# Re-homing the FFN/final gain, the gather buffers and the seventh slot's down weights within SBUF, with the down load moved into the mixer phase

A Trainium2 kernel in raw Bass, reviewed for correctness before it was run.

## The reference

~~~python
import math
import jax, jax.numpy as jnp
from jax import lax
import numpy as np
D_MODEL = 1024
BATCH = 1
SEQ = 512
DEPTH = 1
CHUNK = 64
N_META = 16
D_CONV = D_MODEL // 4
CONV_WIDTH = 31
N_Q_HEADS = 8
N_KV_HEADS = 2
HEAD_DIM = 64
D_ATTN = N_Q_HEADS * HEAD_DIM
D_KV = N_KV_HEADS * HEAD_DIM
WINDOW = 128
N_PREV_CHUNKS = WINDOW // CHUNK - 1
N_HGRN_HEADS = 4
HGRN_DIM = 64
D_HGRN = N_HGRN_HEADS * HGRN_DIM
D_MIX = D_CONV + D_ATTN + D_HGRN
IN_SPLITS = (2 * D_CONV, D_ATTN, D_KV, D_KV, D_HGRN, D_HGRN, D_HGRN, D_HGRN)
D_IN_PROJ = 2 * D_CONV + D_ATTN + 2 * D_KV + 4 * D_HGRN
N_GROUPS = 4
EXPERTS_PER_GROUP = 8
N_EXPERTS = N_GROUPS * EXPERTS_PER_GROUP
TOP_K = 2
D_EXPERT = D_MODEL // 4
EPS = 1e-6
kernel_name = "hymba_chunked_conv_swa_hgrn2_hmoe"
def _rmsnorm(x, g):
    xf = x.astype(jnp.float32)
    y = xf * lax.rsqrt(jnp.mean(xf * xf, axis=-1, keepdims=True) + EPS)
    return (y * g.astype(jnp.float32)).astype(x.dtype)
def _split_cols(u):
    pts = [int(p) for p in np.cumsum(np.array(IN_SPLITS))[:-1]]
    return jnp.split(u, pts, axis=-1)
def _alibi_slopes(n_heads):
    return jnp.exp2(-8.0 * (jnp.arange(n_heads, dtype=jnp.float32) + 1.0) / n_heads)
def _conformer_conv(u, dw_w, dw_b, ln_g, ln_b):
    a, gate = jnp.split(u, 2, axis=-1)
    h = a * jax.nn.sigmoid(gate)
    h = lax.conv_general_dilated(
        h, dw_w[:, None, :].astype(h.dtype), window_strides=(1,),
        padding=[(CONV_WIDTH - 1, 0)],
        dimension_numbers=('NWC', 'WIO', 'NWC'), feature_group_count=D_CONV)
    hf = (h + dw_b).astype(jnp.float32)
    mu = jnp.mean(hf, axis=-1, keepdims=True)
    var = jnp.mean(jnp.square(hf - mu), axis=-1, keepdims=True)
    hf = (hf - mu) * lax.rsqrt(var + EPS) * ln_g.astype(jnp.float32) + ln_b.astype(jnp.float32)
    return jax.nn.silu(hf).astype(u.dtype)
def _sink_attention(q, k, v, bias, valid, sinks):
    s = jnp.einsum('...ikgd,...jkd->...kgij', q, k).astype(jnp.float32) * (HEAD_DIM ** -0.5)
    s = jnp.where(valid, s + bias, -jnp.inf)
    sink = jnp.broadcast_to(sinks.astype(jnp.float32)[:, :, None, None], s.shape[:-1] + (1,))
    p = jax.nn.softmax(jnp.concatenate([s, sink], axis=-1), axis=-1)[..., :-1]
    return jnp.einsum('...kgij,...jkd->...ikgd', p.astype(v.dtype), v)
def _swa_mixer(q, k, v, sinks):
    B, L, _ = q.shape
    G = N_Q_HEADS // N_KV_HEADS
    q = q.reshape(B, L, N_KV_HEADS, G, HEAD_DIM)
    k = k.reshape(B, L, N_KV_HEADS, HEAD_DIM)
    v = v.reshape(B, L, N_KV_HEADS, HEAD_DIM)
    slopes = _alibi_slopes(N_Q_HEADS).reshape(N_KV_HEADS, G)
    sinks = sinks.reshape(N_KV_HEADS, G)
    qm, km, vm = q[:, :N_META], k[:, :N_META], v[:, :N_META]
    pm = jnp.arange(N_META)
    dist_m = jnp.abs(pm[:, None] - pm[None, :]).astype(jnp.float32)
    out_m = _sink_attention(qm, km, vm, -slopes[:, :, None, None] * dist_m, True, sinks)
    nc = (L - N_META) // CHUNK
    qr = q[:, N_META:].reshape(B, nc, CHUNK, N_KV_HEADS, G, HEAD_DIM)
    kr = k[:, N_META:].reshape(B, nc, CHUNK, N_KV_HEADS, HEAD_DIM)
    vr = v[:, N_META:].reshape(B, nc, CHUNK, N_KV_HEADS, HEAD_DIM)
    def shift(a, p):
        return jnp.pad(a, ((0, 0), (p, 0), (0, 0), (0, 0), (0, 0)))[:, :nc]
    prevs = list(range(N_PREV_CHUNKS, 0, -1))
    kb = jnp.concatenate([jnp.broadcast_to(km[:, None], (B, nc, N_META, N_KV_HEADS, HEAD_DIM))]
                         + [shift(kr, p) for p in prevs] + [kr], axis=2)
    vb = jnp.concatenate([jnp.broadcast_to(vm[:, None], (B, nc, N_META, N_KV_HEADS, HEAD_DIM))]
                         + [shift(vr, p) for p in prevs] + [vr], axis=2)
    c = jnp.arange(nc)[:, None]
    j = jnp.arange(CHUNK)[None, :]
    qpos = N_META + c * CHUNK + j
    kpos = jnp.concatenate([jnp.broadcast_to(pm[None], (nc, N_META))]
                           + [N_META + (c - p) * CHUNK + j for p in prevs] + [qpos], axis=1)
    kvalid = jnp.concatenate([jnp.ones((nc, N_META), bool)]
                             + [jnp.broadcast_to(c >= p, (nc, CHUNK)) for p in prevs]
                             + [jnp.ones((nc, CHUNK), bool)], axis=1)
    dist = jnp.abs(qpos[:, :, None] - kpos[:, None, :]).astype(jnp.float32)
    bias = -slopes[None, :, :, None, None] * dist[:, None, None]
    out_r = _sink_attention(qr, kb, vb, bias, kvalid[:, None, None, None, :], sinks)
    return jnp.concatenate([out_m.reshape(B, N_META, D_ATTN),
                            out_r.reshape(B, nc * CHUNK, D_ATTN)], axis=1)
def _hgrn2_chunk_step(S, inp):
    q, k, v, g = inp
    b = jnp.cumsum(g, axis=2)
    causal = jnp.tril(jnp.ones((CHUNK, CHUNK), bool))[:, :, None]
    decay = jnp.exp(jnp.where(causal, b[:, :, :, None, :] - b[:, :, None, :, :], -jnp.inf))
    A = jnp.einsum('bhtd,bhsd,bhtsd->bhts', q, k, decay)
    o = jnp.einsum('bhtd,bhde->bhte', q * jnp.exp(b), S) + jnp.einsum('bhts,bhse->bhte', A, v)
    b_last = b[:, :, -1:, :]
    S_new = jnp.exp(b_last[:, :, 0])[..., None] * S + jnp.einsum('bhsd,bhse->bhde', k * jnp.exp(b_last - b), v)
    return S_new, o
def _hgrn2_mixer(q, f_logit, i_in, g_out, lb, norm_g):
    B, L, _ = q.shape
    H, dk = N_HGRN_HEADS, HGRN_DIM
    f32 = jnp.float32
    qf = jax.nn.silu(q.astype(f32))
    z = f_logit.astype(f32)
    log_f = jnp.logaddexp(jnp.log(lb), jnp.log1p(-lb) + jax.nn.log_sigmoid(z))
    kf = (1.0 - lb) * jax.nn.sigmoid(-z)
    vf = i_in.astype(f32)
    pad = (-L) % CHUNK
    n = (L + pad) // CHUNK
    def to_chunks(a):
        a = jnp.pad(a, ((0, 0), (pad, 0), (0, 0)))
        return a.reshape(B, n, CHUNK, H, dk).transpose(1, 0, 3, 2, 4)
    S0 = jnp.zeros((B, H, dk, dk), f32)
    _, o = lax.scan(_hgrn2_chunk_step, S0, (to_chunks(qf), to_chunks(kf), to_chunks(vf), to_chunks(log_f)))
    o = o.transpose(1, 0, 3, 2, 4).reshape(B, n * CHUNK, H, dk)[:, pad:]
    o = o * lax.rsqrt(jnp.mean(o * o, axis=-1, keepdims=True) + EPS) * norm_g.astype(f32).reshape(H, dk)
    o = o.reshape(B, L, D_HGRN) * jax.nn.silu(g_out.astype(f32))
    return o.astype(q.dtype)
def _hier_moe(h, w_rg, b_rg, w_re, b_re, w_gate, w_up, w_down):
    B, L, D = h.shape
    f32 = jnp.float32
    x = h.reshape(-1, D)
    N = x.shape[0]
    p_group = jax.nn.softmax((x @ w_rg).astype(f32) + b_rg.astype(f32), axis=-1)
    g_w, g_idx = lax.top_k(p_group, 1)
    e_logits = ((x @ w_re).astype(f32) + b_re.astype(f32)).reshape(N, N_GROUPS, EXPERTS_PER_GROUP)
    e_logits = jnp.take_along_axis(
        e_logits, jnp.broadcast_to(g_idx[:, :, None], (N, 1, EXPERTS_PER_GROUP)), axis=1)[:, 0]
    p_exp = jax.nn.softmax(e_logits, axis=-1)
    e_w, e_idx = lax.top_k(p_exp, TOP_K)
    e_w = e_w / jnp.sum(e_w, axis=-1, keepdims=True)
    comb = jnp.sum(jax.nn.one_hot(e_idx, EXPERTS_PER_GROUP, dtype=f32) * e_w[..., None], axis=1) * g_w
    comb = jax.nn.one_hot(g_idx[:, 0], N_GROUPS, dtype=f32)[:, :, None] * comb[:, None, :]
    wg = w_gate.reshape(N_GROUPS, EXPERTS_PER_GROUP, D, D_EXPERT)
    wu = w_up.reshape(N_GROUPS, EXPERTS_PER_GROUP, D, D_EXPERT)
    wd = w_down.reshape(N_GROUPS, EXPERTS_PER_GROUP, D_EXPERT, D)
    y = jnp.zeros((N, D), f32)
    for grp in range(N_GROUPS):
        act = jax.nn.silu(jnp.einsum('nd,edf->nef', x, wg[grp])) * jnp.einsum('nd,edf->nef', x, wu[grp])
        act = act * comb[:, grp, :, None].astype(act.dtype)
        y = y + jnp.einsum('nef,efd->nd', act, wd[grp]).astype(f32)
    return y.reshape(B, L, D).astype(h.dtype)
def setup_inputs(seed: int = 0) -> dict:
    key = jax.random.key(seed)
    ks = jax.random.split(key, 24)
    def n(k, shape, scale):
        return scale * jax.random.normal(k, shape, jnp.float32)
    return {
        "x": n(ks[0], (BATCH, SEQ, D_MODEL), 1.0),
        "meta_tokens": n(ks[1], (N_META, D_MODEL), 1.0),
        "mix_norm": 1.0 + n(ks[2], (DEPTH, D_MODEL), 0.02),
        "w_in": n(ks[3], (DEPTH, D_MODEL, D_IN_PROJ), D_MODEL ** -0.5),
        "conv_dw_w": n(ks[4], (DEPTH, CONV_WIDTH, D_CONV), CONV_WIDTH ** -0.5),
        "conv_dw_b": n(ks[5], (DEPTH, D_CONV), 0.02),
        "conv_ln_g": 1.0 + n(ks[6], (DEPTH, D_CONV), 0.02),
        "conv_ln_b": n(ks[7], (DEPTH, D_CONV), 0.02),
        "attn_sinks": n(ks[8], (DEPTH, N_Q_HEADS), 0.5),
        "hgrn_lb_logits": n(ks[9], (DEPTH, D_HGRN), 0.5),
        "hgrn_norm_g": 1.0 + n(ks[10], (DEPTH, D_HGRN), 0.02),
        "w_out": n(ks[11], (DEPTH, D_MIX, D_MODEL), D_MIX ** -0.5),
        "ffn_norm": 1.0 + n(ks[12], (DEPTH, D_MODEL), 0.02),
        "w_router_group": n(ks[13], (DEPTH, D_MODEL, N_GROUPS), D_MODEL ** -0.5),
        "b_router_group": n(ks[14], (DEPTH, N_GROUPS), 0.01),
        "w_router_expert": n(ks[15], (DEPTH, D_MODEL, N_EXPERTS), D_MODEL ** -0.5),
        "b_router_expert": n(ks[16], (DEPTH, N_EXPERTS), 0.01),
        "w_exp_gate": n(ks[17], (DEPTH, N_EXPERTS, D_MODEL, D_EXPERT), D_MODEL ** -0.5),
        "w_exp_up": n(ks[18], (DEPTH, N_EXPERTS, D_MODEL, D_EXPERT), D_MODEL ** -0.5),
        "w_exp_down": n(ks[19], (DEPTH, N_EXPERTS, D_EXPERT, D_MODEL), D_EXPERT ** -0.5),
        "final_norm": 1.0 + n(ks[20], (D_MODEL,), 0.02),
    }
def reference(x, meta_tokens, mix_norm, w_in, conv_dw_w, conv_dw_b, conv_ln_g, conv_ln_b,
              attn_sinks, hgrn_lb_logits, hgrn_norm_g, w_out, ffn_norm, w_router_group,
              b_router_group, w_router_expert, b_router_expert, w_exp_gate, w_exp_up,
              w_exp_down, final_norm):
    B = x.shape[0]
    h_res = jnp.concatenate([jnp.broadcast_to(meta_tokens[None].astype(x.dtype), (B, N_META, D_MODEL)), x], axis=1)
    lbs = jnp.cumsum(jax.nn.softmax(hgrn_lb_logits.astype(jnp.float32), axis=0), axis=0)
    lbs = lbs - lbs[0]
    for l in range(DEPTH):
        h = _rmsnorm(h_res, mix_norm[l])
        u = h @ w_in[l]
        u_conv, q_a, k_a, v_a, q_h, f_h, i_h, g_h = _split_cols(u)
        y_conv = _conformer_conv(u_conv, conv_dw_w[l], conv_dw_b[l], conv_ln_g[l], conv_ln_b[l])
        y_attn = _swa_mixer(q_a, k_a, v_a, attn_sinks[l])
        y_hgrn = _hgrn2_mixer(q_h, f_h, i_h, g_h, lbs[l], hgrn_norm_g[l])
        h_res = h_res + jnp.concatenate([y_conv, y_attn, y_hgrn], axis=-1) @ w_out[l]
        h_res = h_res + _hier_moe(_rmsnorm(h_res, ffn_norm[l]), w_router_group[l], b_router_group[l],
                                  w_router_expert[l], b_router_expert[l], w_exp_gate[l],
                                  w_exp_up[l], w_exp_down[l])
    return _rmsnorm(h_res, final_norm)[:, N_META:]
_drawn_inputs = setup_inputs
def setup_inputs(seed=0):
    import zlib
    import numpy as np
    out = dict(_drawn_inputs(seed))
    spreads = {}
    factors = {'conv_ln_g': 9.369,
     'conv_ln_b': 3.949,
     'attn_sinks': 15.319,
     'hgrn_norm_g': 11.845,
     'b_router_group': 11.442,
     'b_router_expert': 12.745,
     'final_norm': 8.67,
     'ffn_norm': 2.673}
    for name, (base, spread) in spreads.items():
        noise = np.random.default_rng([zlib.crc32(name.encode()), seed]).standard_normal(out[name].shape)
        drawn = base * np.exp(spread * noise) if base else spread * noise
        out[name] = __import__('jax').numpy.asarray(drawn.astype(out[name].dtype))
    for name, factor in factors.items():
        out[name] = (out[name] * factor).astype(out[name].dtype)
    return out
~~~

## The kernel before

This version passed the check below.

Parts that the change does not touch are left out, as marked.

~~~python
import numpy as np
import concourse.bass as bass
from concourse import mybir
from collections import namedtuple
from contextlib import ExitStack
F32 = mybir.dt.float32
I32 = mybir.dt.int32
U32 = mybir.dt.uint32
ALU = mybir.AluOpType
ACT = mybir.ActivationFunctionType
AX = mybir.AxisListType.X
P = 128
D = 1024
KT = D // P
SEQ = 512
NT = SEQ // P
META = 16
CHUNK = 64
NC_ = SEQ // CHUNK
TAPS = 31
HD = 64
NQ, NKV = 8, 2
NE, NG, EPG = 32, 4, 8
DE = 256
EPS = 1e-6
LEVELS = (32, 16, 8, 4, 2, 1)
BC = 64
XS = 2
RING = 7
SLOTS = 4
HELD = RING - SLOTS
HEAVY, MID = 4, 10
AT_MID = RING + HEAVY
AT_LIGHT = AT_MID + MID - HELD
LIGHT = NE - AT_LIGHT
MID_COL = HEAVY
LIGHT_COL = MID_COL + MID // 2
MID_LESS = 2 * (AT_MID - HELD) - 4 * MID_COL - AT_LIGHT + 4 * LIGHT_COL
HEAVY_LESS = 2 * RING + 2 * MID_COL - AT_MID + HELD
assert MID_LESS == AT_LIGHT
ET = NT - 1
EARLY = SLOTS // 2
AT_REST = LIGHT_COL + -(-LIGHT // 4)
AT_REST += AT_REST % 2
REST = (range(0, SLOTS),)
COLUMNS = AT_REST + len(REST)
MORE = NE
NCOL = COLUMNS + MORE
ROWS_A, ROWS_B = 64, 32
# ... lines 50 to 62 left out
PLAN = rows_plan()
AT_ONCE = 3
ORDER = [(0, 0), (0, 1), (1, 0), (1, 1), (2, 0), (1, 2), (1, 3), (2, 1)]
ORDER += [(i, n) for i in range(AT_ONCE, len(PLAN)) for n in range(len(PLAN[i][2]))]
assert sorted(ORDER) == [(i, n) for i, c in enumerate(PLAN) for n in range(len(c[2]))]
USE = []
# ... lines 69 to 73 left out
BLOCKS = []
# ... lines 75 to 77 left out
LAST_OF = [max(n for n, k in enumerate(BLOCKS) if k.s == s) for s in range(NE)]
END_OF = [max(n for n, k in enumerate(BLOCKS) if k.i == i) for i in range(len(PLAN))]
AHEAD = 4
TURNED_IN = {1: 1, 3: 2}
TURNED_IN.update({END_OF[i - 1]: i for i in range(AT_ONCE, len(PLAN))})
assert all(b < min(n for n, k in enumerate(BLOCKS) if k.i == i) and (i < 2 or b > END_OF[i - 2]) for b, i in TURNED_IN.items())
KIND = [k for k, _, _ in PLAN]
LAST = len(PLAN) - 1
LAST_ROWS = max(row + size for _, row, size in PLAN[LAST][2])
OWN = len(BLOCKS) - len(PLAN[LAST][2])
MIX_AT = 18
GAIN_AT = 32
GAIN_AFTER = min(i for i, n in enumerate(END_OF) if n >= MIX_AT + NT)
GATHERED = [i for i, k in enumerate(KIND) if k != "picked"]
PICKED = KIND.index("picked")
# ... lines 93 to 96 left out
FROM_END = slice(1, 3)
assert PLAN[PICKED][1] % 2 == 0
FAR = 8192
NEG = -1.0e30
C_A, C_GATE, C_Q, C_K, C_V = 0, 256, 512, 1024, 1152
C_HQ, C_HF, C_HI, C_HG = 1280, 1536, 1792, 2048
D_IN = 2304
K_ID = 0
K_ONE = K_ID + P
K_EPS = K_ONE + P
K_FIRST = K_EPS + 1
K_TRI = K_FIRST
K_MEAN = K_TRI + P
K_HEAD = K_MEAN + P
K_RESET = K_HEAD + P
K_MASK = K_RESET + SEQ
K_DIST = K_MASK + (len(LEVELS) + 1) * CHUNK
DW = CHUNK + META + P
K_IOTA = K_DIST + NT * DW
K_TOK = K_IOTA + P
K_KEY = K_TOK + NT
K_KEYC = K_KEY + NE
K_ALL = K_KEYC + 1
K_DEAD = K_MASK
FAST = ("a", "hq", "hf", "hg", "q0", "q1")
P1, P6, P5, P2, P7, P3, P4 = range(7)
U2, S15, C22, C12, C21 = range(5)
FAST_COL = {"a": C_A, "hq": C_HQ, "hf": C_HF, "hg": C_HG, "q0": C_Q, "q1": C_Q + 2 * P}
FAST_BANKS = {"a": (4, 5, 6), "hq": (0, 1, 2), "hf": (4, 5, 6), "hg": (0, 1, 2), "q0": (4, 3, 2), "q1": (4, 5, 6)}
EDGE = META + 2 * P
KH = KT // 2
def part_count(n, o):
    return 7 * FAST.index(n) + o + 1
def added_count(n, o):
# ... lines 131 to 161 left out
def trunk(nc, x, w_in, attn_sinks, w_out, ffn_norm, w_router_group, b_router_group, w_router_expert,
          b_router_expert, final_norm, w_exp, turned, params, table, normed, expert_out, resid, out):
    ctx = ExitStack()
    with ctx:
        def sb(name, shape, dt=F32, of=ctx):
            return of.enter_context(nc.sbuf_tensor(name, shape, dt))
        def sem(name):
            return ctx.enter_context(nc.semaphore(name))
        bank_pair = [ctx.enter_context(nc.psum_tensor(f"bank_pair{i}", [P, 1024], F32)) for i in range(4)]
        bank = [bank_pair[i // 2][:, i % 2 * 512:(i % 2 + 1) * 512] for i in range(8)]
        area_w = sb("area_w", [P, KT * D_IN])
        area_x = sb("area_x", [P, NT * D + P])
        w_sums = sb("w_sums", [P, 2 * 3 * KH * P])
        cst = sb("cst", [P, K_ALL])
        cols = sb("cols", [P, 78 + KT])
        sink = sb("sink", [P, NQ])
        stat = sb("stat", [P, 64])
        rbias = sb("rbias", [P, NG + NE])
        gain_out = sb("gain_out", [P, D])[:, :]
        tab = sb("tab", [1, 1 + MORE + NE], I32)
        kept = w_sums
        area_h = sb("area_h", [P, KT * (META + SEQ)])
        area_m = sb("area_m", [P, KT * SEQ])
        area_g = sb("area_g", [P, KT * D_IN])
        at = [0]
        def cut(area, n, shape=None):
            a = area[:, at[0]:at[0] + n]
            at[0] += n
# ... lines 190 to 196 left out
        TT = META + SEQ
# ... lines 198 to 200 left out
        KW = META + P
        PIECE = KT * DE
# ... lines 203 to 208 left out
        PARTS = 3 * KH * P
# ... lines 210 to 232 left out
        keys = [kT[:, g, :, :].rearrange("p j k -> p (j k)") for g in range(2)]
        vp = cut(area_g, NT * P).rearrange("p (j e) -> p j e", j=NT)
        vm = cut(area_g, P)
        at[0] += KT
        ffn_gain = cols[:, 78:78 + KT]
        va = cst[:, K_RESET:K_RESET + NT * P].rearrange("p (j e) -> p j e", j=NT)
        at[0] = K_DEAD
        wr = cut(cst, KT * (NG + NE)).rearrange("p (k n) -> p k n", k=KT)
        h_low = cut(cst, 4 * P).rearrange("p (k t) -> p k t", k=4)
        gain = gain_out
        hgrn_cols = [w_in_sb[:, k, C_HQ:C_HQ + 1024] for k in range(3, 7)]
        k2 = hgrn_cols[0].rearrange("p (c i e) -> p c i e", c=NC_, i=2)
        k2m = w_in_sb[:, 7, D_IN - 128:].rearrange("p (i e) -> p i e", i=2)
        state = hgrn_cols[1].rearrange("p (c i e) -> p c i e", c=NC_, i=2)
        A = hgrn_cols[2].rearrange("p (c t) -> p c t", c=2)
        osq = hgrn_cols[3].rearrange("p (c t) -> p c t", c=2)
        at[0] = 7 * KT * DE
        on_queries, *sc = [cut(area_w, 4 * DW).rearrange("p (h k) -> p h k", h=4) for _ in range(3)]
        sc.append(on_queries)
# ... lines 252 to 261 left out
        SCORES_AT = 8
        MEANS_AT = 1
        SQUARES_AT = 4
        NORM_AT = 8
        LAST_PART_AT = 10
        ADD_AT = (5, 11)
        TURN_BANK = {(0, 0): 0, (0, 1): 1, (1, 0): 2, (1, 1): 3, (2, 0): 5, (2, 1): 6, (3, 0): 3, (3, 1): 5}
# ... lines 269 to 287 left out
        o_done = sem("o_done"); o_taken = sem("o_taken"); osq_done = sem("osq_done"); ms_done = sem("ms_done"); orstd = sem("orstd"); y_h = sem("y_h")
        conv_done = sem("conv_done"); conv_means = sem("conv_means"); cen_done = sem("cen_done")
        conv_factor = sem("conv_factor"); cnorm = sem("cnorm"); y_c = sem("y_c")
        s_done = sem("s_done"); s_ready = sem("s_ready"); p_exp = sem("p_exp"); p_ready = sem("p_ready")
        pT = sem("pT"); pa_ready = sem("pa_ready"); pb_ready = sem("pb_ready"); pv = sem("pv"); y_a = sem("y_a")
        sums_ready = sem("sums_ready"); part_made = sem("part_made")
        first_copied = sem("first_copied"); parts_added = sem("parts_added"); first_out = sem("first_out")
        slot_of = [area_w[:, PIECE * 3:PIECE * 6], area_w[:, PIECE * 6:PIECE * 9], area_g[:, 0:PIECE * 3],
                   area_g[:, PIECE * 3:PIECE * 6], area_g[:, PIECE * 6:PIECE * 9], area_w[:, 0:PIECE * 3]]
        down_of_slot = [a[:, 0:PIECE] for a in slot_of] + [area_h[:, 2 * D:2 * D + PIECE]]
        gate_up_of_slot = [a[:, PIECE:3 * PIECE] for a in slot_of] + [area_x[:, 0:2 * PIECE]]
        w_down = [a.rearrange("p (f n) -> p f n", f=2) for a in down_of_slot]
        w_gate_up = [a.rearrange("p (w k n) -> p w k n", w=2, k=KT) for a in gate_up_of_slot]
        JUNK = NT * 2 * D
        xf = area_h[:, 0:NT * D].rearrange("p (j d) -> p j d", j=NT)
        xg = [xf[:, i, :] for i in range(XS)]
        x_picked = xf[:, XS, :]
        xT = [area_m[:, i * KT * P:(i + 1) * KT * P].rearrange("p (k c) -> p k c", k=KT) for i in range(2)]
        yb = [area_m[:, 2 * KT * P + i * D:2 * KT * P + (i + 1) * D] for i in range(2)]
        sg, ab, aT = (cst[:, K_MEAN + i * P:K_MEAN + (i + 1) * P] for i in range(3))
        ye = [a[:, 0:NT * D].rearrange("p (j d) -> p j d", j=NT) for a in (slot_of[5], slot_of[4])]
        at[0] = 0
        NR = NG + NE
        late = area_m[:, 3 * D:4 * D]
        of_pick = cut(late, 2 * NT * NE).rearrange("p (k j n) -> p k j n", k=2, j=NT)
        key, quarter, packed, short, t_l, t_h = (cut(late, NE) for _ in range(6))
# ... lines 314 to 383 left out
        PROD = ["gate0", "gate1", "k", "v0", "v1", "v2", "v3", "vm"]
        COL = {"gate0": C_GATE, "gate1": C_GATE + P, "k": C_K}
        LOADS = [(C_A, 256), (C_K, 256), (C_HQ, 256), (C_HF, 256), (C_HG, 256), (C_Q, 512), (C_HI, 256)]
        LOAD_OF = {"a": 0, "k": 1, "hq": 2, "hf": 3, "hg": 4, "q": 5, "v": 6}
        GATE_KS = (slice(0, 2), slice(2, 4), slice(4, 8))
        EVAC = ["k", "gate0", "gate1", *PROD[3:]]
# ... lines 390 to 393 left out
        HALF = TT // 2
        BANKS = {"gate0": (0, 1), "gate1": (2, 3), "k": (6, 7), "v0": (0,), "v1": (1,), "v2": (2,), "v3": (3,), "vm": (4,)}
# ... lines 396 to 427 left out
        def load_gate(sp, of, slot, d):
            sp.dma_start(w_gate_up[slot][:, 0], of(w_exp)[:, PIECE:2 * PIECE].rearrange("p (k n) -> p k n", k=KT)).then_inc(d, 16)
        def load_up(sp, of, slot, d):
            sp.dma_start(w_gate_up[slot][:, 1], of(w_exp)[:, 2 * PIECE:].rearrange("p (k n) -> p k n", k=KT)).then_inc(d, 16)
        def load_gate_up(sp, of, slot, d):
            sp.dma_start(gate_up_of_slot[slot], of(w_exp)[:, PIECE:]).then_inc(d, 16)
        def load_down(sp, of, slot, d):
            sp.dma_start(down_of_slot[slot], of(w_exp)[:, 0:PIECE]).then_inc(d, 16)
        def mixer_sync(sp):
            w_v = w_in[0].rearrange("(k p) n -> p k n", p=P)
# ... lines 438 to 454 left out
            def w_out_in(i):
                sp.dma_start(w_out_sb[:, i], wo_v[:, :, i * 512:(i + 1) * 512]).then_inc(d_wout[i], 16)
            sp.wait_ge(part_made, part_count("q1", P4))
            sp.wait_ge(g_done, 10)
            sp.wait_ge(o_done, 1)
            w_out_in(0)
            sp.dma_start(kept[:, :].rearrange("p (j d) -> p j d", j=ET), x[0, 0:ET * P, :].rearrange("(j p) d -> p j d", p=P)).then_inc(d_resid, 16)
            sp.dma_start(xr[ET], x[0, ET * P:, :]).then_inc(d_resid, 16)
            w_out_in(1)
            def of(s_):
# ... lines 465 to 474 left out
            for k in range(2):
                sp.dma_start(expert_out[k * SEQ:(k + 1) * SEQ, :].rearrange("(p j) d -> p (j d)", p=P),
                             slot_of[2][:, PIECE:3 * PIECE]).then_inc(d_fill, 16)
            sp.wait_ge(y_a, 2 * NT)
            load_gate_up(sp, of(1), 1, d_gu[1])
            sp.wait_ge(wr_ready, 1)
            load_gate_up(sp, of(4), 4, d_gu[4])
            sp.wait_ge(oproj, 2 * NT - 1)
            load_down(sp, of(5), 5, d_dn[5])
            load_gate(sp, of(5), 5, d_gu[5])
            sp.wait_ge(h2_done, 2 * NT)
            sp.dma_start(resid[ET * P:, :], xr[ET]).then_inc(d_spill, 16)
            sp.wait_ge(oproj, 2 * NT)
            load_down(sp, of(0), 0, d_dn[0])
            load_up(sp, of(5), 5, d_gu[5])
            sp.wait_ge(d_spill, 16)
            sp.wait_ge(xf_ready, NT)
            load_gate_up(sp, of(6), 6, d_gu[6])
        def mixer_scalar(act):
            an = [0]
# ... lines 495 to 501 left out
            for k in range(KT):
                act.wait_ge(d_x[k // 2], 16)
                nc.scalar.activation(hT[:, k, :], raw[:, k, :], ACT.Square).then_inc(squared, 1)
            act.wait_ge(d_cst, 16)
            act.wait_ge(ss_done, 1)
# ... lines 507 to 523 left out
            def first_copy(n):
                act.wait_ge(part_made, part_count(n, P1))
                nc.scalar.activation(head_of(n, 1), part_bank(n, "A")[:, lead_of(n):EDGE], ACT.Copy,
                                     scale=HD ** -0.5 if n[0] == "q" else 1.0).then_inc(first_copied, 1)
            def first_tile(n, func):
                act.wait_ge(part_made, part_count(n, P2))
                nc.scalar.activation(head_of(n, 0), part_bank(n, "A")[:, lead_of(n):EDGE], func,
                                     scale=HD ** -0.5 if n[0] == "q" else 1.0).then_inc(first_out, 1)
# ... lines 532 to 620 left out
            act.wait_ge(cen_done, 2)
            nc.scalar.activation(osq, mixT[:, 0:2, :], ACT.Square).then_inc(conv_factor, 1)
            act.wait_ge(conv_means, 2)
            act.wait_ge(lev_w, len(LEVELS))
# ... lines 625 to 634 left out
            def head_squares(ti):
                if ti == 0:
                    act.wait_ge(o_done, 1)
                    nc.scalar.activation(qf[:, ti, :], bank[7][:, :], ACT.Square).then_inc(osq_done, 1)
                    nc.scalar.activation(o_sb[:, ti, :], bank[7][:, :], ACT.Copy).then_inc(o_taken, 1)
                else:
                    act.wait_ge(o_taken, ti + 1)
                    nc.scalar.activation(qf[:, ti, :], o_sb[:, ti, :], ACT.Square).then_inc(osq_done, 1)
            def head_factor(ti):
                act.wait_ge(ms_done, ti + 1)
# ... lines 645 to 647 left out
            def probs(u):
                act.wait_ge(s_ready, u + 1)
                i = u % 3
                for h in range(4):
                    lo = HD if u < 2 else 0
                    nc.scalar.activation(sc[i][:, h, lo:], sc[i][:, h, lo:], ACT.Exp, bias=mx[i][:, h:h + 1],
                                         accum_out=rs[i][:, h:h + 1]).then_inc(a_step, 1); an[0] += 1
                nc.scalar.activation(es[i], es[i], ACT.Exp).then_inc(p_exp, 1)
            def tile_a(u):
# ... lines 657 to 665 left out
            def heads_out(u):
                act.wait_ge(pv, u + 1)
                p, g = u // 2, u % 2
                if u == 0:
                    act.wait_ge(cnorm, 2)
                src = bank[4][:, 0:256].rearrange("p (i t) -> p i t", i=2)
                nc.scalar.activation(mixT[:, 2 + 2 * g:4 + 2 * g, p * P:(p + 1) * P], src, ACT.Copy).then_inc(y_a, 1)
            def second_norm(j):
                act.wait_ge(h2_done, 2 * j + 2)
                step(nc.scalar.activation(xf[:, j, :], xr[j], ACT.Square, accum_out=ss[:, j:j + 1]))
                step(nc.scalar.activation(rstd[:, j:j + 1], ss[:, j:j + 1], ACT.Ln, bias=eps, scale=1.0 / D))
                nc.scalar.activation(rstd[:, j:j + 1], rstd[:, j:j + 1], ACT.Exp, scale=-0.5).then_inc(fstat, 1)
            def router_half(j):
                act.wait_ge(xfT, 2 * j + 2)
                src = bank[TURN_BANK[j, 1]][:, :].rearrange("p (k t) -> p k t", k=4)
                nc.scalar.activation(mixT[:, 4:8, j * P:(j + 1) * P], src, ACT.Copy).then_inc(hfT_a, 1)
            U = 2 * NT
            probs(0)
            head_squares(0)
# ... lines 685 to 716 left out
        def mixer_vector(dve):
# ... lines 718 to 726 left out
            V = nc.vector
# ... lines 728 to 760 left out
            def add_part(n, o):
# ... lines 762 to 765 left out
                elif o == C12:
                    dve.wait_ge(parts_added, added_count(n, U2))
                dve.wait_ge(part_made, part_count(n, (P6, P5, P7, P3, P4)[o]))
                part = part_bank(n, "BCBCB"[o])[:, lead_of(n) if o == C21 else META:EDGE]
                p1 = head_of(n, 1)
# ... lines 771 to 825 left out
            dve.wait_ge(evac, taken("gate1"))
            dve.wait_ge(part_made, part_count("a", P2))
            mark(V.tensor_tensor(head_of("a", 0), part_bank("a", "A")[:, 0:EDGE], sig[:, 0, 0:EDGE], ALU.mult))
            weight_sums("hf", range(2))
# ... lines 830 to 851 left out
            V.scalar_tensor_tensor(out=lf, in0=zt, scalar=0.0, in1=b, op0=ALU.min, op1=ALU.subtract).then_inc(gates, 1)
            V.scalar_tensor_tensor(out=kf, in0=zt, scalar=0.0, in1=b, op0=ALU.max, op1=ALU.add).then_inc(gates, 1)
            dve.wait_ge(gates, 2)
            for i in range(2):
# ... lines 856 to 1084 left out
            def early_rows():
# ... lines 1086 to 1094 left out
                V.tensor_tensor(early_slot, cst[:, K_IOTA:K_IOTA + ROWS_A].unsqueeze(1).to_broadcast(by_row),
                                early_row.rearrange("p k j -> p (k j)").unsqueeze(2).to_broadcast(by_row), ALU.is_equal).then_inc(match, 1)
            def early_index():
                dve.wait_ge(slots, 1)
# ... lines 1099 to 1110 left out
            U = 2 * NT
            for u in range(U):
# ... lines 1113 to 1132 left out
                if u == 3:
                    dve.wait_ge(d_rt, 64)
                    V.tensor_tensor(wr, wr, ffn_gain.unsqueeze(2).to_broadcast([P, KT, NR]), ALU.mult).then_inc(wr_ready, 1)
                    mark(V.tensor_scalar(falling, cst[:, K_IOTA:K_IOTA + NE], -1.0, float(NE), ALU.mult, ALU.add))
                    build_codes()
# ... lines 1138 to 1164 left out
            dve.wait_ge(v_step, vn[0])
            V.tensor_tensor(gexp, logit[:, :, 0:NG], gm.unsqueeze(2).to_broadcast([P, NT, NG]), ALU.subtract).then_inc(wdiff, 1)
            V.tensor_tensor(wd, m2, m1, ALU.subtract).then_inc(wdiff, 1)
            normed_rows(3)
# ... lines 1169 to 1174 left out
            def sort_in():
# ... lines 1176 to 1193 left out
                V.tensor_tensor(rest_is.rearrange("p (e r) -> p e r", e=len(REST[0])),
                                cst[:, K_IOTA + 1:K_IOTA + 1 + ROWS_B].unsqueeze(1).to_broadcast(by_rest),
                                rest_rank.unsqueeze(2).to_broadcast(by_rest), ALU.is_equal).then_inc(rest_in, 1)
                mark(V.tensor_tensor(rank[:, ET, fixed], rank[:, ET, fixed], late_by, ALU.add))
                mark(V.scalar_tensor_tensor(out=short[:, fixed], in0=short[:, fixed], scalar=0.0, in1=beyond_early,
# ... lines 1199 to 1229 left out
            def places():
# ... lines 1231 to 1250 left out
                mark(V.copy_predicated(row_f, from_end, row_r))
                step(V.copy_predicated(col_f, beyond, col_x))
                step(V.copy_predicated(row_f, beyond, row_x))
                by_block = [P, 2 * NT, NCOL]
                blocks = block_is.rearrange("p k j b -> p (k j) b")
                step(V.tensor_tensor(blocks, cst[:, K_IOTA:K_IOTA + NCOL].unsqueeze(1).to_broadcast(by_block),
                                     col_f.rearrange("p k j -> p (k j)").unsqueeze(2).to_broadcast(by_block), ALU.is_equal))
                mark(V.tensor_tensor(blocks, blocks,
                                     tok2.rearrange("p k j -> p (k j)").unsqueeze(2).to_broadcast(by_block), ALU.mult))
                for k in range(2):
                    for j in range(0, NT, 2):
                        V.tensor_tensor(slot_is[:, k, j:j + 2, :], cst[:, K_IOTA:K_IOTA + P].unsqueeze(1).to_broadcast([P, 2, P]),
                                        row_f[:, k, j:j + 2].unsqueeze(2).to_broadcast([P, 2, P]), ALU.is_equal).then_inc(match, 1)
                step(V.tensor_scalar(unplaced, tok2, 0.0, None, ALU.is_lt))
                mark(V.scalar_tensor_tensor(out=in_last, in0=col_f, scalar=float(PLAN[LAST][1]), in1=unplaced, op0=ALU.is_equal, op1=ALU.mult))
                mark(V.scalar_tensor_tensor(out=in_spare, in0=col_f, scalar=float(COLUMNS), in1=unplaced, op0=ALU.is_ge, op1=ALU.mult))
            def index():
                dve.wait_ge(slots, 2)
                step(V.tensor_scalar(idx_s, bank[7][:, 0:NCOL], float(FAR), None, ALU.add))
# ... lines 1270 to 1297 left out
            def gain_taken(h):
                dve.wait_ge(mix_turned, 2 + h)
                V.tensor_copy(gain_out[:, h * 512:(h + 1) * 512], bank[7][:, :]).then_inc(mix_ready, 1)
            return sort_in, order, experts, words, places, index, spare_in, spares, last_rows, last_rows_turned, gain_taken
        def mixer_tensor(pe):
            T = nc.tensor
# ... lines 1304 to 1328 left out
            def fast_part(n, o):
# ... lines 1330 to 1358 left out
                for k in range(KH):
                    ins = T.matmul(out_b, w[:, k, :], h[:, k, :], start=(k == 0 and o in (P1, P6, P5)), stop=(k == KH - 1),
                                   skip_group_check=o not in (P1, P6, P5))
                ins.then_inc(part_made, 1)
            def values_of(i):
                pe.wait_ge(d_win[LOAD_OF["k"]], 16)
# ... lines 1365 to 1551 left out
            pe.wait_ge(g_used, 2 * (nl + 1))
            pe.wait_ge(first_out, FAST.index("q1"))
            pe.wait_ge(parts_added, added_count("q1", C21))
            scores(1)
            hgrn_output(0, range(NC_ // 2, NC_))
            U = 2 * NT
# ... lines 1558 to 1610 left out
            pe.wait_ge(d_xg[0], 16)
            turn_x(T, xg[0]).then_inc(xT_made, 1)
            pe.wait_ge(hfT_v, 5)
            router(3, bank[6], range(4, KT)).then_inc(logits, 1)
        def mixer_gpsimd(pool):
            Q = nc.gpsimd
            Q.dma_start(sink[:, :], attn_sinks.to_broadcast([P, NQ])).then_inc(d_sink, 16)
            pool.wait_ge(product, 1)
            Q.dma_start(rbias[:, 0:NG], b_router_group[0:1, :].to_broadcast([P, NG])).then_inc(d_rt, 16)
            Q.dma_start(rbias[:, NG:], b_router_expert[0:1, :].to_broadcast([P, NE])).then_inc(d_rt, 16)
            Q.dma_start(gain, ffn_norm[0:1, :].to_broadcast([P, D])).then_inc(d_gain, 16)
            pool.wait_ge(g_used, 2 * (len(LEVELS) + 1))
            Q.dma_start(wr[:, :, 0:NG], w_router_group[0].rearrange("(k p) n -> p k n", p=P)).then_inc(d_rt, 16)
            Q.dma_start(wr[:, :, NG:], w_router_expert[0].rearrange("(k p) n -> p k n", p=P)).then_inc(d_rt, 16)
            for j in range(ET):
                pool.wait_ge(xf_ready, j + 1)
                Q.dma_start(normed[j * P:(j + 1) * P, :], xf[:, j, :]).then_inc(d_norm, 16)
        NB = len(BLOCKS)
        MIX_BANK = ((2, 3), (1, 6), (7, 0), (4, 5))
        WHOLE = 2
        total = bank_pair[2][:, :]
        weight_of = area_x[:, 0:2 * P].rearrange("p (k n) -> p k n", k=2)
        ROOM_FROM = max(LAST_OF[RING - 1::RING]) + 1
        SUMS = 2 * ET
# ... lines 1635 to 1681 left out
        def sent_in_all(u):
            return 16 * len(range(u, LAST, 2))
        def rows_back(queue, with_resid):
            for j in range(NT):
                if with_resid and j == ET:
                    queue.dma_start(xr[j], resid[j * P:(j + 1) * P, :]).then_inc(d_spill, 16)
                for k in range(2):
                    queue.dma_start(ye[k][:, j, :], expert_out[k * SEQ + j * P:k * SEQ + (j + 1) * P, :]).then_inc(d_x[j], 16)
        def experts_sync(sp):
            sp.wait_ge(xT_made, PICKED + 1)
            sp.wait_ge(d_norm, 16 * NT)
            load_down(sp, lambda w: w[RING - 1], RING - 1, d_dn[RING - 1])
            sp.wait_ge(d_fill, 32)
            sp.wait_ge(tables, 1)
            for s_ in range(RING, NE):
                slot = s_ % RING
                e = sp.value_load(tab[0:1, 1 + MORE + USE[s_]:2 + MORE + USE[s_]], min_val=0, max_val=NE - 1)
                of = lambda w: w[bass.ds(e, 1)].rearrange("a p n -> (a p) n")
                sp.wait_ge(gu_done, LAST_OF[s_ - RING] + 1)
                load_gate_up(sp, of, slot, d_gu[slot])
                sp.wait_ge(dn_done, LAST_OF[s_ - RING] + 1)
                load_down(sp, of, slot, d_dn[slot])
            sp.wait_ge(gu_done, max(LAST_OF[RING - 1::RING]) + 1)
            sp.wait_ge(tables, 2)
            more = sp.value_load(tab[0:1, 0:1], min_val=0, max_val=MORE)
# ... lines 1707 to 1727 left out
        def experts_scalar(act, weights):
            A_ = nc.scalar
            def x_half(i):
                act.wait_ge(xT_made, i + 1)
                A_.activation(xT_half(i, 0), bank_half(0)[:, :, 0:rows_of(i)], ACT.Copy).then_inc(xT_lo, 1)
            def x_halves(i):
# ... lines 1734 to 1744 left out
                if k.size == BC:
                    A_.activation(y_part(yb[k.i % 2], k.row, 0), src[0:BC, :], ACT.Copy).then_inc(y_lo, 1)
                    A_.activation(y_part(yb[k.i % 2], k.row, 1), src[BC:P, :], ACT.Copy).then_inc(y_hi, 1)
                else:
                    for q in range(4):
                        ins = A_.activation(y_quarter(yb[k.i % 2], k.row, q), src[q * 32:(q + 1) * 32, 0:256], ACT.Copy)
                        if q % 2 == 1:
                            ins.then_inc(y_lo if q == 1 else y_hi, 1)
            def rows_taken():
                act.wait_ge(d_norm, 16 * ET)
                for h in range(2):
                    act.wait_ge(picked_rows, h + 1)
                    A_.activation(x_picked[:, h * 512:(h + 1) * 512], bank[2 + h][:, :], ACT.Copy).then_inc(rows_picked, 1)
            def silu_of(b_):
                act.wait_ge(gu_done, b_ + 1)
                if b_ >= 1:
                    act.wait_ge(act_ready, b_)
                if BLOCKS[b_].size == BC:
                    A_.activation(sg, bank[b_ % 2][:, 0:P], ACT.Silu).then_inc(sg_ready, 1)
# ... lines 1764 to 1799 left out
            def row_stats(j, s, src):
                A_.activation(area_w[:, JUNK:JUNK + D], src, ACT.Square, accum_out=ss[:, j:j + 1]).then_inc(nstep, 1)
                act.wait_ge(nstep, s + 2 * j + 1)
                A_.activation(rstd[:, j:j + 1], ss[:, j:j + 1], ACT.Ln, bias=eps, scale=1.0 / D).then_inc(nstep, 1)
                act.wait_ge(nstep, s + 2 * j + 2)
                A_.activation(rstd[:, j:j + 1], rstd[:, j:j + 1], ACT.Exp, scale=-0.5).then_inc(ostat, 1)
# ... lines 1806 to 1825 left out
        def experts_vector(dve, sort_in, order, experts, words, places, index, spare_in, spares, last_rows, last_rows_turned, gain_taken):
            V = nc.vector
            def x_half(i):
                dve.wait_ge(xT_made, i + 1)
                V.tensor_copy(xT_half(i, 1), bank_half(1)[:, :, 0:rows_of(i)]).then_inc(xT_hi, 1)
            def act_turned(b_):
# ... lines 1832 to 1950 left out
        def experts_tensor(pe):
            T = nc.tensor
# ... lines 1953 to 1977 left out
            def pick_rows():
                pe.wait_ge(xT_lo, PICKED)
                pe.wait_ge(xT_hi, PICKED)
                pe.wait_ge(xf_ready, NT)
                pe.wait_ge(rest_in, 1)
                for h in range(2):
                    T.matmul(bank[2 + h][0:rows_of(PICKED), :], rest_is, xf[:, ET, h * 512:(h + 1) * 512],
                             start=True, stop=True).then_inc(picked_rows, 1)
            def x_turn(i):
                pe.wait_ge(xT_lo, i)
                pe.wait_ge(xT_hi, i)
                if KIND[i] == "picked":
                    pe.wait_ge(rows_picked, 2)
                    turn_x(T, x_picked).then_inc(xT_made, 1)
                else:
                    pe.wait_ge(d_xg[buffer_of(i)], 16 * gathers_to(i))
                    turn_x(T, xg[buffer_of(i)]).then_inc(xT_made, 1)
            def last_rows_turned():
                pe.wait_ge(mix_made, NT)
# ... lines 1997 to 1999 left out
            def gain_spread(h):
                pe.wait_ge(d_gain, 32)
                pe.wait_ge(mix_ready, 1 + h)
                T.matmul(bank[7][:, :], cst[0:1, K_ONE:K_ONE + P], gain_out[0:1, h * 512:(h + 1) * 512],
# ... lines 2004 to 2040 left out
            def out_of(b_):
                k = BLOCKS[b_]
                pe.wait_ge(aT_ready, b_ + 1)
                pe.wait_ge(d_dn[k.s % RING], 16 * (k.s // RING + 1))
                if b_ >= 2:
                    pe.wait_ge(y_lo, b_ - 1)
                    pe.wait_ge(y_hi, b_ - 1)
                f = down if k.size == BC else down_small
                f(T, bank[5 + b_ % 2], k.s % RING).then_inc(dn_done, 1)
            def gate_up_loads(s_):
                return 16 * (s_ // RING + (2 if s_ % RING == 5 else 1))
            def gate_up_first(b_):
# ... lines 2053 to 2056 left out
                if b_ >= 2:
                    pe.wait_ge(act_ready, b_ - 1)
                pe.wait_ge(d_gu[k.s % RING], gate_up_loads(k.s))
                gate_up_of(b_, range(KT // 2))
            def gate_up_second(b_):
# ... lines 2062 to 2109 left out
            with pe.If(more > 0):
                pe.wait_ge(summed, NT)
                with pe.Fori(0, more) as m:
                    pe.wait_ge(m_xg, m * 16 + 16)
                    pe.sem_inc(passed, 1)
                    turn_x(T, xg[0]).then_inc(m_xT, 1)
                    pe.wait_ge(m_xTr, m * 2 + 2)
                    pe.wait_ge(m_w, m * 32 + 32)
# ... lines 2118 to 2123 left out
        def experts_gpsimd(pool):
            Q = nc.gpsimd
            def index_of(i, early, late_):
                kind, c, _ = PLAN[i]
                return bass.IndirectOffsetOnAxis(ap=(early if kind == "early" else late_)[:, c:c + 1].bitcast(U32), axis=0)
            def rows_in(i):
                n = ET * P if KIND[i] == "early" else SEQ
                c = GATHERED.index(i) - XS
                if c >= 0:
                    pool.wait_ge(xT_made, GATHERED[c] + 1)
                Q.indirect_dma_start(xg[buffer_of(i)], None, normed[0:n, :], index_of(i, idx_eg, idx_g),
                                     bounds_check=n - 1, oob_is_err=False).then_inc(d_xg[buffer_of(i)], 16)
            def rows_out(i):
                pool.wait_ge(y_lo, END_OF[i] + 1)
                pool.wait_ge(y_hi, END_OF[i] + 1)
                Q.indirect_dma_start(expert_out, index_of(i, idx_es, idx_s),
                                     yb[i % 2], None, bounds_check=2 * SEQ - 1, oob_is_err=False).then_inc(d_sc[i % 2], 16)
            def column(dst, idx, m, steps):
                Q.tensor_copy(dst, idx[0:BC, bass.ds(m + COLUMNS, 1)]).then_inc(m_col, 1)
                pool.wait_ge(m_col, steps)
                pool.sem_inc(passed, 1)
            pool.wait_ge(d_norm, 16 * ET)
            pool.wait_ge(routed, 1)
            early_in, late_in = ([i for i in GATHERED if KIND[i] == k] for k in ("early", "late"))
            rows_in(early_in[0])
            rows_in(early_in[1])
            pool.wait_ge(xf_ready, NT)
            Q.dma_start(normed[ET * P:, :], xf[:, ET, :]).then_inc(d_norm, 16)
            pool.wait_ge(d_fill, 32)
            rows_out(0)
            pool.wait_ge(d_norm, 16 * NT)
            pool.wait_ge(routed, 2)
            rows_in(late_in[0])
            rows_in(late_in[1])
            rows_out(1)
            for i in range(2, LAST):
                if i + 3 < len(PLAN):
                    rows_in(i + 3)
                rows_out(i)
                if i == GAIN_AFTER:
                    pool.wait_ge(mix_made, NT)
                    Q.dma_start(gain_out[0:1, :], final_norm.rearrange("(a d) -> a d", a=1)).then_inc(d_gain, 16)
            for s_ in range(XS):
                pool.wait_ge(d_xg[s_], 16 * len([c for c in GATHERED if buffer_of(c) == s_]))
            for u in range(2):
                pool.wait_ge(d_sc[u], sent_in_all(u))
# ... lines 2170 to 2207 left out
_INS = ["x", "w_in", "attn_sinks", "w_out", "ffn_norm", "w_router_group", "b_router_group", "w_router_expert",
# ... lines 2209 to 2212 left out
def token_columns(meta_tokens, x):
    t = np.concatenate([meta_tokens, x[0]], axis=0)
    return np.ascontiguousarray(t.T.reshape(KT, P, META + SEQ).transpose(1, 0, 2).reshape(P, KT * (META + SEQ)))
def param_columns(conv_dw_w, mix_norm, conv_dw_b, conv_ln_g, conv_ln_b, hgrn_norm_g, ffn_norm):
    parts = (conv_dw_w, mix_norm, conv_dw_b, conv_ln_g, conv_ln_b, hgrn_norm_g, ffn_norm)
    return np.ascontiguousarray(np.concatenate([a[0].reshape(-1, P) for a in parts]).T)
def kernel(**inputs):
# ... lines 2220 to 2225 left out
    for name in _INS:
        a = _np.ascontiguousarray(inputs[name])
        arrays[f"in_{name}"] = a
        args.append(nc.dram_tensor(f"in_{name}", a.shape, _mybir.dt.from_np(a.dtype), kind="ExternalInput").ap())
    arrays["in_w_exp"] = expert_rows(*(_np.asarray(inputs[f"w_exp_{n}"]) for n in ("gate", "up", "down")))
    args.append(nc.dram_tensor("in_w_exp", arrays["in_w_exp"].shape, F32, kind="ExternalInput").ap())
    arrays["in_turned"] = token_columns(*(_np.asarray(inputs[n]) for n in ("meta_tokens", "x")))
    args.append(nc.dram_tensor("in_turned", arrays["in_turned"].shape, F32, kind="ExternalInput").ap())
    arrays["in_params"] = param_columns(*(_np.asarray(inputs[n]) for n in (
        "conv_dw_w", "mix_norm", "conv_dw_b", "conv_ln_g", "conv_ln_b", "hgrn_norm_g", "ffn_norm")))
    args.append(nc.dram_tensor("in_params", arrays["in_params"].shape, F32, kind="ExternalInput").ap())
    arrays["in_table"] = shape_constants()
    args.append(nc.dram_tensor("in_table", arrays["in_table"].shape, F32, kind="ExternalInput").ap())
    normed = nc.dram_tensor("normed", (SEQ, D), F32, kind="Internal").ap()
    expert_out = nc.dram_tensor("expert_out", (2 * SEQ, D), F32, kind="Internal").ap()
    out = nc.dram_tensor("out_0", (1, SEQ, D), F32, kind="ExternalOutput").ap()
    resid = nc.dram_tensor("resid", (SEQ, D), F32, kind="Internal").ap()
# ... lines 2243 to 2246 left out
~~~

## The change

The change lets the seventh ring slot's down-projection weights load during the mixer phase instead of waiting for the picked rows to be turned. They now go over `xf` rows 0 and 1 once those rows have been written to `normed`. The gain moves into `xf` row 3, the second gather buffer gets the former gain allocation, and the first gather buffer shares `xf` row 2 with the picked rows. Waits are added or moved so that each region is free before its next use.

~~~diff
--- before.py
+++ after.py
@@ -176,9 +176,9 @@
         cols = sb("cols", [P, 78 + KT])
         sink = sb("sink", [P, NQ])
         stat = sb("stat", [P, 64])
         rbias = sb("rbias", [P, NG + NE])
-        gain_out = sb("gain_out", [P, D])[:, :]
+        gathered = sb("gathered", [P, D])[:, :]
         tab = sb("tab", [1, 1 + MORE + NE], I32)
         kept = w_sums
         area_h = sb("area_h", [P, KT * (META + SEQ)])
         area_m = sb("area_m", [P, KT * SEQ])
@@ -238,9 +238,10 @@
         va = cst[:, K_RESET:K_RESET + NT * P].rearrange("p (j e) -> p j e", j=NT)
         at[0] = K_DEAD
         wr = cut(cst, KT * (NG + NE)).rearrange("p (k n) -> p k n", k=KT)
         h_low = cut(cst, 4 * P).rearrange("p (k t) -> p k t", k=4)
-        gain = gain_out
+        gain = area_h[:, 3 * D:4 * D]
+        gain_out = gain
         hgrn_cols = [w_in_sb[:, k, C_HQ:C_HQ + 1024] for k in range(3, 7)]
         k2 = hgrn_cols[0].rearrange("p (c i e) -> p c i e", c=NC_, i=2)
         k2m = w_in_sb[:, 7, D_IN - 128:].rearrange("p (i e) -> p i e", i=2)
         state = hgrn_cols[1].rearrange("p (c i e) -> p c i e", c=NC_, i=2)
@@ -293,16 +294,17 @@
         sums_ready = sem("sums_ready"); part_made = sem("part_made")
         first_copied = sem("first_copied"); parts_added = sem("parts_added"); first_out = sem("first_out")
         slot_of = [area_w[:, PIECE * 3:PIECE * 6], area_w[:, PIECE * 6:PIECE * 9], area_g[:, 0:PIECE * 3],
                    area_g[:, PIECE * 3:PIECE * 6], area_g[:, PIECE * 6:PIECE * 9], area_w[:, 0:PIECE * 3]]
-        down_of_slot = [a[:, 0:PIECE] for a in slot_of] + [area_h[:, 2 * D:2 * D + PIECE]]
+        down_of_slot = [a[:, 0:PIECE] for a in slot_of] + [area_h[:, 0:PIECE]]
         gate_up_of_slot = [a[:, PIECE:3 * PIECE] for a in slot_of] + [area_x[:, 0:2 * PIECE]]
         w_down = [a.rearrange("p (f n) -> p f n", f=2) for a in down_of_slot]
         w_gate_up = [a.rearrange("p (w k n) -> p w k n", w=2, k=KT) for a in gate_up_of_slot]
         JUNK = NT * 2 * D
         xf = area_h[:, 0:NT * D].rearrange("p (j d) -> p j d", j=NT)
-        xg = [xf[:, i, :] for i in range(XS)]
-        x_picked = xf[:, XS, :]
+        xg = [xf[:, 2, :], gathered]
+        x_picked = xg[0]
+        assert PIECE == 2 * D and XS == 2
         xT = [area_m[:, i * KT * P:(i + 1) * KT * P].rearrange("p (k c) -> p k c", k=KT) for i in range(2)]
         yb = [area_m[:, 2 * KT * P + i * D:2 * KT * P + (i + 1) * D] for i in range(2)]
         sg, ab, aT = (cst[:, K_MEAN + i * P:K_MEAN + (i + 1) * P] for i in range(3))
         ye = [a[:, 0:NT * D].rearrange("p (j d) -> p j d", j=NT) for a in (slot_of[5], slot_of[4])]
@@ -481,8 +483,10 @@
             load_gate_up(sp, of(4), 4, d_gu[4])
             sp.wait_ge(oproj, 2 * NT - 1)
             load_down(sp, of(5), 5, d_dn[5])
             load_gate(sp, of(5), 5, d_gu[5])
+            sp.wait_ge(d_norm, 16 * 2)
+            load_down(sp, of(RING - 1), RING - 1, d_dn[RING - 1])
             sp.wait_ge(h2_done, 2 * NT)
             sp.dma_start(resid[ET * P:, :], xr[ET]).then_inc(d_spill, 16)
             sp.wait_ge(oproj, 2 * NT)
             load_down(sp, of(0), 0, d_dn[0])
@@ -671,9 +675,9 @@
                 src = bank[4][:, 0:256].rearrange("p (i t) -> p i t", i=2)
                 nc.scalar.activation(mixT[:, 2 + 2 * g:4 + 2 * g, p * P:(p + 1) * P], src, ACT.Copy).then_inc(y_a, 1)
             def second_norm(j):
                 act.wait_ge(h2_done, 2 * j + 2)
-                step(nc.scalar.activation(xf[:, j, :], xr[j], ACT.Square, accum_out=ss[:, j:j + 1]))
+                step(nc.scalar.activation(xf[:, j, :] if j < ET else gathered, xr[j], ACT.Square, accum_out=ss[:, j:j + 1]))
                 step(nc.scalar.activation(rstd[:, j:j + 1], ss[:, j:j + 1], ACT.Ln, bias=eps, scale=1.0 / D))
                 nc.scalar.activation(rstd[:, j:j + 1], rstd[:, j:j + 1], ACT.Exp, scale=-0.5).then_inc(fstat, 1)
             def router_half(j):
                 act.wait_ge(xfT, 2 * j + 2)
@@ -1256,8 +1260,10 @@
                 step(V.tensor_tensor(blocks, cst[:, K_IOTA:K_IOTA + NCOL].unsqueeze(1).to_broadcast(by_block),
                                      col_f.rearrange("p k j -> p (k j)").unsqueeze(2).to_broadcast(by_block), ALU.is_equal))
                 mark(V.tensor_tensor(blocks, blocks,
                                      tok2.rearrange("p k j -> p (k j)").unsqueeze(2).to_broadcast(by_block), ALU.mult))
+                dve.wait_ge(picked_rows, 2)
+                dve.wait_ge(d_norm, 16 * NT)
                 for k in range(2):
                     for j in range(0, NT, 2):
                         V.tensor_tensor(slot_is[:, k, j:j + 2, :], cst[:, K_IOTA:K_IOTA + P].unsqueeze(1).to_broadcast([P, 2, P]),
                                         row_f[:, k, j:j + 2].unsqueeze(2).to_broadcast([P, 2, P]), ALU.is_equal).then_inc(match, 1)
@@ -1617,12 +1623,13 @@
             Q.dma_start(sink[:, :], attn_sinks.to_broadcast([P, NQ])).then_inc(d_sink, 16)
             pool.wait_ge(product, 1)
             Q.dma_start(rbias[:, 0:NG], b_router_group[0:1, :].to_broadcast([P, NG])).then_inc(d_rt, 16)
             Q.dma_start(rbias[:, NG:], b_router_expert[0:1, :].to_broadcast([P, NE])).then_inc(d_rt, 16)
-            Q.dma_start(gain, ffn_norm[0:1, :].to_broadcast([P, D])).then_inc(d_gain, 16)
             pool.wait_ge(g_used, 2 * (len(LEVELS) + 1))
             Q.dma_start(wr[:, :, 0:NG], w_router_group[0].rearrange("(k p) n -> p k n", p=P)).then_inc(d_rt, 16)
             Q.dma_start(wr[:, :, NG:], w_router_expert[0].rearrange("(k p) n -> p k n", p=P)).then_inc(d_rt, 16)
+            pool.wait_ge(part_made, part_count("q1", P4))
+            Q.dma_start(gain, ffn_norm[0:1, :].to_broadcast([P, D])).then_inc(d_gain, 16)
             for j in range(ET):
                 pool.wait_ge(xf_ready, j + 1)
                 Q.dma_start(normed[j * P:(j + 1) * P, :], xf[:, j, :]).then_inc(d_norm, 16)
         NB = len(BLOCKS)
@@ -1687,11 +1694,8 @@
                     queue.dma_start(xr[j], resid[j * P:(j + 1) * P, :]).then_inc(d_spill, 16)
                 for k in range(2):
                     queue.dma_start(ye[k][:, j, :], expert_out[k * SEQ + j * P:k * SEQ + (j + 1) * P, :]).then_inc(d_x[j], 16)
         def experts_sync(sp):
-            sp.wait_ge(xT_made, PICKED + 1)
-            sp.wait_ge(d_norm, 16 * NT)
-            load_down(sp, lambda w: w[RING - 1], RING - 1, d_dn[RING - 1])
             sp.wait_ge(d_fill, 32)
             sp.wait_ge(tables, 1)
             for s_ in range(RING, NE):
                 slot = s_ % RING
@@ -1750,9 +1754,9 @@
                         ins = A_.activation(y_quarter(yb[k.i % 2], k.row, q), src[q * 32:(q + 1) * 32, 0:256], ACT.Copy)
                         if q % 2 == 1:
                             ins.then_inc(y_lo if q == 1 else y_hi, 1)
             def rows_taken():
-                act.wait_ge(d_norm, 16 * ET)
+                act.wait_ge(xT_made, 1)
                 for h in range(2):
                     act.wait_ge(picked_rows, h + 1)
                     A_.activation(x_picked[:, h * 512:(h + 1) * 512], bank[2 + h][:, :], ACT.Copy).then_inc(rows_picked, 1)
             def silu_of(b_):
@@ -2129,9 +2133,9 @@
             def rows_in(i):
                 n = ET * P if KIND[i] == "early" else SEQ
                 c = GATHERED.index(i) - XS
                 if c >= 0:
-                    pool.wait_ge(xT_made, GATHERED[c] + 1)
+                    pool.wait_ge(xT_made, max(GATHERED[c], PICKED) + 1)
                 Q.indirect_dma_start(xg[buffer_of(i)], None, normed[0:n, :], index_of(i, idx_eg, idx_g),
                                      bounds_check=n - 1, oob_is_err=False).then_inc(d_xg[buffer_of(i)], 16)
             def rows_out(i):
                 pool.wait_ge(y_lo, END_OF[i] + 1)
@@ -2145,11 +2149,12 @@
             pool.wait_ge(d_norm, 16 * ET)
             pool.wait_ge(routed, 1)
             early_in, late_in = ([i for i in GATHERED if KIND[i] == k] for k in ("early", "late"))
             rows_in(early_in[0])
-            rows_in(early_in[1])
             pool.wait_ge(xf_ready, NT)
             Q.dma_start(normed[ET * P:, :], xf[:, ET, :]).then_inc(d_norm, 16)
+            pool.wait_ge(fstat, NT)
+            rows_in(early_in[1])
             pool.wait_ge(d_fill, 32)
             rows_out(0)
             pool.wait_ge(d_norm, 16 * NT)
             pool.wait_ge(routed, 2)
~~~

## The check

The check is the build for the chip, then a run in the instruction-level simulator with its race detector on. The run must end, and the outputs must be finite and agree with the reference within bounds. The ways it can end:

A. it passes
B. a data race: two accesses to the same memory (SBUF, PSUM or DRAM) that nothing orders, a PSUM bank conflict among them
C. a semaphore race: a wait that different increments can meet, or an increment or clear that is not ordered with a wait and can change what the wait sees
D. deadlock or hang: instructions wait on each other for ever, whether the build finds the cycle, the simulator stops, or the run times out
E. NaN or inf turns up in an output or on the way
F. wrong values: finite, but they differ from the reference by more than the check allows
G. a read of memory that was never written or still holds another tile's data, or an access out of bounds
H. the build refuses the kernel: no space, an operand or instruction that the hardware rules do not allow, or a check of the builder such as low-precision accumulation
I. the chip stops the program with an error

## The review, before the run

**New map of `area_h`.** Columns 0:2D hold xf0 and xf1, then slot 6's down weights. Columns 2D:3D hold xf2, then `xg[0]` and `x_picked`. Columns 3D:4D hold the gain, then xf3, then apparently `slot_is`, then `gain_out`. These late uses do not overlap in columns, so only the order in time matters.

**Least trusted: `sp.wait_ge(d_norm, 16 * 2)` before `load_down(sp, of(RING - 1), ...)`.**
- The load overwrites xf0 and xf1, which two DMAs into `normed` read.
- The pool issues three such DMAs in `for j in range(ET)`, all on `d_norm`, 16 each. Only `xf_ready` gates them, and the pool does not wait on `d_norm` between them.
- Row 2's DMA needs only `xf_ready` 3. Nothing makes it wait for rows 0 and 1 to land, or for SP to pass its wait.
- The total is 48 and the wait asks for 32, so any two transfers, or parts of three, can meet it: 16 + 0 + 16, or 12 + 8 + 12.
- The Trainium skill (DMA: Bandwidth & Descriptors) says that completion is not FIFO per issuing engine, and that in-flight DMAs sharing a semaphore can fill each other's count. Value 32 therefore does not prove that xf0 and xf1 have been read.
- The other visible `d_norm` waits are sound. 48 is the full count issued before the pool's own wait, and the fourth DMA comes after that wait. 64 is the full total.
- The visible code elsewhere gives overlapping transfers separate semaphores (`d_xg[2]`, `d_sc[2]`, `d_win`, `d_wout`). This wait is the exception. The removed code waited for `16 * NT`.

**Gain over dead `hT`.** The load now follows `g_used` 14 and `part_count("q1", P4)` = 7·5+6+1 = 42, the last fast part. The value products also read h. They are probably earlier on the in-order PE, but those lines are not shown, so some risk of a data race remains.

**xf3 as gain.** `second_norm(3)` now puts its squares in `gathered`, so the gain survives. `normed_rows(3)` comes last and can multiply in place, element over element. The early gain DMA still adds 16 to `d_gain`; the second comes after `mix_made`, so 32 is a full total.

**`slot_is`.** The new waits on `picked_rows` 2 and `d_norm` 64 cover xf3's two visible later readers, the PE pick and the DMA to `normed`. The `picked_rows` wait makes DVE depend on `pick_rows`, which waits for `xT_lo` and `xT_hi` at `PICKED`. It hangs if PE waits for the `match` increments of `slot_is` before the pick. The call order is not shown, so a small hang risk remains.

**`xg[0]` and `x_picked`.** The first gather follows `d_norm` 48, so xf2 is already out. `rows_taken` waits `xT_made` 1, after that gather has been turned. With the picked chunk at plan index 1, the next gather waits `max(0, 1) + 1` = 2, after the picked rows are turned. Safe.

**`xg[1]` = `gathered`.** The squares fill all 128 rows, and `pool.wait_ge(fstat, NT)` orders them before the gather. Rows skipped as out of bounds therefore hold finite data, with no uninitialised read. The next gather into it waits `xT_made` 3, after its own turn.

**SP order.** Waiting for two normed rows before the spill makes no visible cycle: the pool's DMAs need `xf_ready` and do not need the spill. `d_dn[6]` still gets one load before the ring loop.

**Shapes and numerics.** `PIECE == 2 * D` fits 0:2D. The arithmetic is unchanged and `gathered` takes over the old gain allocation, so space and build limits look unaffected.

The waits around rows 2 and 3 close. The partial count on `d_norm` does not.

Chances: A 25%, B 12%, C 48%, D 9%, E 1%, F 2%, G 1%, H 1%, I 1%.

Forecast: C.

## The result

The version failed with a semaphore race.

~~~text
SemaphoreRace: SP (I-93) waits for semaphore $176 d_norm >= 32, which can be met by Pool (I-5810) (incremented it to 16), Pool (I-5812) (incremented it to 32) and also by Pool (I-5812) (incremented it to 32), Pool (I-5814) (incremented it to 48): on hardware the wait may pass after either.
~~~

## The repair

A later version passed the same check. Against the failing version:

~~~diff
--- before.py
+++ after.py
@@ -478,19 +478,19 @@
                 sp.dma_start(expert_out[k * SEQ:(k + 1) * SEQ, :].rearrange("(p j) d -> p (j d)", p=P),
                              slot_of[2][:, PIECE:3 * PIECE]).then_inc(d_fill, 16)
             sp.wait_ge(y_a, 2 * NT)
             load_gate_up(sp, of(1), 1, d_gu[1])
             sp.wait_ge(wr_ready, 1)
             load_gate_up(sp, of(4), 4, d_gu[4])
             sp.wait_ge(oproj, 2 * NT - 1)
             load_down(sp, of(5), 5, d_dn[5])
             load_gate(sp, of(5), 5, d_gu[5])
-            sp.wait_ge(d_norm, 16 * 2)
+            sp.wait_ge(d_norm, 16 * ET)
             load_down(sp, of(RING - 1), RING - 1, d_dn[RING - 1])
             sp.wait_ge(h2_done, 2 * NT)
             sp.dma_start(resid[ET * P:, :], xr[ET]).then_inc(d_spill, 16)
             sp.wait_ge(oproj, 2 * NT)
             load_down(sp, of(0), 0, d_dn[0])
             load_up(sp, of(5), 5, d_gu[5])
             sp.wait_ge(d_spill, 16)
             sp.wait_ge(xf_ready, NT)
             load_gate_up(sp, of(6), 6, d_gu[6])
~~~

## Why

**The lines.** The change added two lines to the SP program:

`sp.wait_ge(d_norm, 16 * 2)`
`load_down(sp, of(RING - 1), RING - 1, d_dn[RING - 1])`

The load writes `area_h[:, 0:PIECE]`. Since `PIECE == 2 * D`, that is exactly `xf[:, 0, :]` and `xf[:, 1, :]`. The wait was meant to prove that the DMAs reading those two rows had finished.

**The increments.** They come from the pool's loop:

`for j in range(ET):`
`pool.wait_ge(xf_ready, j + 1)`
`Q.dma_start(normed[j * P:(j + 1) * P, :], xf[:, j, :]).then_inc(d_norm, 16)`

`ET` is `NT - 1` = 3, so there are three trips and the counter passes 16, 32 and 48. The only other visible increment of `d_norm` follows `pool.wait_ge(d_norm, 16 * ET)` in `experts_gpsimd`. The message's Pool instructions bring the counter to 16, 32 and 48, so I-5810, I-5812 and I-5814 are trips 0, 1 and 2.

**How the message comes about.**
- Trip 2 needs only `xf_ready` at 3. It waits neither for trips 0 and 1 to land nor for SP to have passed its wait.
- All three transfers can therefore be in flight on one semaphore when SP asks for 32 out of a possible 48.
- The tool names two sets that meet the wait: I-5810 with I-5812, and I-5812 with I-5814. In the second set I-5810, the DMA out of row 0, is not among those that met it. SP could then start the load over a row that is still being read.

**The repair.** It is one line: `sp.wait_ge(d_norm, 16 * ET)`.
- Before the fourth DMA is issued, the pool has issued 3 × 16 = 48 on this semaphore, so only all three transfers complete can give 48.
- The fourth cannot supply part of it, because the pool itself waits for 48 before issuing that one.
- Past this wait rows 0 and 1 have certainly been copied out. This is a cure, not a silenced check.
- The price is that the load also waits for row 2, whose bytes it does not touch. The change in time is not shown.

A separate semaphore for trips 0 and 1, if the kernel had one to spare, with a wait for its full 32 would also make the count unambiguous, without waiting for row 2 (not run).

**Lines with nothing to do with it.** The later version differs in that single line and passes. These parts of the change are therefore not the cause and stood the check unchanged:
- the move of the gain into `xf` row 3;
- `gathered` as `xg[1]` and as the place for the last squares;
- the added waits before `slot_is`;
- `max(GATHERED[c], PICKED) + 1`;
- the reordered early gathers.

**Not settled.** The failing run reports a possible order of completions. It does not show that the load actually overwrote a row before its copy.

## On a chip

It could do harm: the wait may pass with part of row 0 or row 1 not yet copied, and expert weights could then land in `normed` in place of normalised tokens. This rests on the Trainium skill (DMA: Bandwidth & Descriptors), which reports stale data on trn2 when DMAs in flight share a semaphore and a later one's increments fill the count. How often the timing of this kernel would allow it is not shown.

## The review in hindsight

The forecast was right. The deciding step was to count the increments against the wait: "The total is 48 and the wait asks for 32", together with the observation that only `xf_ready` gates the third DMA. The review also showed that the waits for 48 and 64 are full totals, and 48 is the value the repair uses.

Two details were weak. The splits "16 + 0 + 16, or 12 + 8 + 12" do not fit the same Trainium skill page (DMA: Bandwidth & Descriptors). These 128-partition transfers run on all 16 engines, and an engine's semaphore write lands only after that engine's earlier writes. The count of a later DMA then cannot exceed that of an earlier one. A split that fits is 16 + 15 + 1, where one engine has finished three shares and another only one. The conclusion stands.

The claim that the code "elsewhere gives overlapping transfers separate semaphores" is too broad. `d_rt` and `d_fill` are each shared by several DMAs. What makes their visible waits safe is that they ask for the full total: 64 for four loads and 32 for two.

## What to carry to other kernels

When a wait on a DMA semaphore is added or moved, count every increment that can be issued before the semaphore reaches the value waited for, not only those it is meant for. If that sum exceeds the value waited for, the wait does not say which transfers have finished, even when one queue issued them in order. Two repairs to consider are a wait for the full total that can have been issued by then, and a separate semaphore for the transfers that matter, itself waited on to its full total.
